# A change to a kernel

A Trainium2 kernel in raw Bass. Each change is traced through the code before it is run; then its result is given, and at the end why.

## The inputs

From the reference program:

~~~python
D_MODEL = 1024
BATCH = 1
SEQ = 512
DEPTH = 1
N_META = 16
BLOCK = 128
META_PAD = BLOCK - N_META
HEAD_DIM = 64
SB_HEADS = (D_MODEL // 2) // HEAD_DIM
RWKV_HEADS = (D_MODEL // 2) // HEAD_DIM
SB_WIDTH = SB_HEADS * HEAD_DIM
RWKV_WIDTH = RWKV_HEADS * HEAD_DIM
MIX_WIDTH = SB_WIDTH + RWKV_WIDTH
D_FF = 2816
W_LORA = 32
A_LORA = 32
G_LORA = 96
N_RWKV_COLS = 3 * RWKV_WIDTH + W_LORA + A_LORA + G_LORA
IN_COLS = 3 * SB_WIDTH + N_RWKV_COLS
RMS_EPS = 1e-6
LNX_EPS = 64e-5
GRID_W = 64
A_HEADS = 4
B_HEADS = 8
NA_ROWS_MAX = 8
NA_COLS = 16
C_HEADS = 8
C_KV_HEADS = 2
WINDOW = 128
T5_BUCKETS = 32
T5_MAX_DIST = 128
N_BRANCH = 3
BRANCH_W = 512
A_COLS = 3 * A_HEADS * 2 * HEAD_DIM
B_COLS = 3 * B_HEADS * HEAD_DIM
C_COLS = (C_HEADS + 2 * C_KV_HEADS) * HEAD_DIM
IN_COLS_2 = A_COLS + B_COLS + C_COLS
EPS = 1e-6
NEG = -1e30
_drawn_inputs = setup_inputs
def setup_inputs(seed=0):
    out = dict(first_inputs(seed))
    for name, value in second_inputs(seed + 1).items():
        if name != "x":
            out[name + "_2"] = value
    return out
def setup_inputs(seed=0):
    import zlib
    import numpy as np
    out = dict(_drawn_inputs(seed))
    spreads = {}
    factors = {'ffn1_norm': 4.651,
     'mix_norm': 2.909,
     'rwkv_w_up': 3.522,
     'rwkv_k_k': 20.167,
     'rwkv_k_a': 2.77,
     'rwkv_lnx_w': 21.291,
     'rwkv_lnx_b': 21.362,
     'ffn2_norm': 6.824,
     'lambda_q2_2': 4.614,
     'lambda_k2_2': 175.288,
     'subln_gain_2': 2.885,
     'sink_logits_2': 66.333,
     'norm_ffn2_2': 3.049}
    for name, (base, spread) in spreads.items():
        noise = np.random.default_rng([zlib.crc32(name.encode()), seed]).standard_normal(out[name].shape)
        drawn = base * np.exp(spread * noise) if base else spread * noise
        out[name] = __import__('jax').numpy.asarray(drawn.astype(out[name].dtype))
    for name, factor in factors.items():
        out[name] = (out[name] * factor).astype(out[name].dtype)
    return out
~~~

## The kernel

This version passes the check below. Parts that the changes do not touch are left out, as marked.

~~~python
import itertools
import math
from contextlib import ExitStack
import numpy as np
import concourse.bass as bass
from concourse import mybir
F32 = mybir.dt.float32
F32R = mybir.dt.float32r
ALU = mybir.AluOpType
ACT = mybir.ActivationFunctionType
AX = mybir.AxisListType
D = 1024
DT = D // 128
NM, SEQ = 16, 512
L = NM + SEQ
HALF = L // 2
DFF = 2816
FT = DFF // 128
HD = 64
# ... lines 20 to 23 left out
CH = 64
# ... lines 25 to 31 left out
FRONT = CH - NM
LP = FRONT + L
VECS = {}
def _vec_columns():
    at = 0
    for name, n in [("ffn1_norm", 8), ("mix_norm", 8), ("ffn2_norm", 8), ("final_norm", 8),
                    ("mu", 12), ("mu_wa", 1), ("mu_g", 1), ("w0", 4), ("a0", 4), ("k_k", 4),
                    ("k_a", 4), ("r_k", 4), ("lnx_w", 4), ("lnx_b", 4), ("norm_ffn1_2", 8),
                    ("norm_mix_2", 8), ("norm_ffn2_2", 8), ("final_norm_2", 8), ("subln", 1),
                    ("lq1", 1), ("lk1", 1), ("lq2", 1), ("lk2", 1)]:
        VECS[name] = at
        at += n
    return at
# ... lines 45 to 51 stand in the diff
    + [f"level_{b}" for b in LEVELS])}
C_RESET = C_CHUNK + 64 * len(CHUNK)
NCONST = C_RESET + L
def shape_constants():
    c = np.zeros((128, NCONST), np.float32)
    p, f = np.arange(128)[:, None], np.arange(128)[None, :]
    def put(name, m):
        c[:, CONSTS[name]:CONSTS[name] + 128] = m
# ... lines 60 to 65 stand in the diff
    s, t = p % CH, np.arange(CH)[None, :]
    put_chunk("neg_strict", np.where(s < t, -1.0, 0.0))
    put_chunk("strict", s < t)
    for name in ("incl", "incl_again"):
        put_chunk(name, s <= t)
    put_chunk("first_t", np.where((s // 2 == t // 2) & (s % 2 == 1) & (t % 2 == 0), -1.0, 0.0))
    put_chunk("first_u", np.where((s // 2 == t // 2) & (s % 2 == 0) & (t % 2 == 1), -1.0, 0.0))
    for name in ("ident", "ident_again"):
# ... lines 74 to 76 left out
    reset = np.ones(L, np.float32)
# ... lines 78 to 117 left out
def unit_places(dram):
    return {name: i for i, (name, _) in enumerate(weight_plan(dram))}
SEMAPHORES = (
    ["load", "cst", "eps", "small", "gate_up", "rows", "stored"]
    + [f"x{k}" for k in range(DT)] + [f"w_in{i}" for i in range(NR)]
    + ["w_hi", "w_lo", "w_used",
       "n_hi", "n_lo", "sq", "acc", "rsum", "root", "inv", "spread", "rt",
       "scaled", "silu", "h1", "h2", "h_hi", "h_lo", "added", "w_added", "normed",
       "qk", "v_out", "raw0", "sh_raw", "sh_diff", "sh_mix", "tanh",
       "sb_ends", "sb_z", "sb_keep", "sb_scan", "sb_diff", "sb_turn", "sb_pt", "sb_val", "sb_copy", "a_neg",
       "kn", "lora", "sig", "asig", "ksq", "lw", "ran", "dec", "dinv", "knorm", "am", "kp", "rk", "rkb", "kroot",
       "ends", "chi", "rho", "bonus", "guard", "rec", "kk", "kappa", "kap", "beta",
       "cleared", "scored", "nb", "xc", "fscored", "turned", "bcv", "t1", "tu", "xv", "vh",
       "lt", "half", "pm", "corner", "ks", "rs", "solved", "sa", "updated", "outs", "grown", "state", "yb",
# ... lines 132 to 145 stand in the diff
    def __init__(self, engine, sems):
        self.engine, self.sems, self.passed = engine, sems, {}
    def wait_ge(self, name, value):
        if value > self.passed.get(name, 0):
            self.passed[name] = value
            self.engine.wait_ge(self.sems[name], value + GOES_ON.get(name, ("", 0))[1])
def taken_in_turn(takes, slots):
    at = {}
    for i, (name, _) in enumerate(takes):
        at[name] = (i % slots, takes[i - slots][1] if i >= slots else ("load", 0))
# ... lines 156 to 239 left out
def build(nc, dram, out):
    ctx = ExitStack()
    with ctx:
        S = {name: ctx.enter_context(nc.semaphore("s_" + name)) for name in SEMAPHORES}
# ... lines 244 to 247 left out
        def place(name, at, *shape, dtype=F32):
            n = -(-int(np.prod(shape)) // 8) * 8
            assert at % 8 == 0 and at + n <= total_cols, (name, at, n, total_cols)
            while name in names:
                name += "_"
            names.add(name)
            t = nc.alloc_sbuf_tensor_at(name, [128, *shape], dtype, offset=base + 4 * at)
            return t[tuple(slice(None) for _ in range(len(shape) + 1))], at + n
        X, at = place("X", 0, DT, L)
        WR, at = place("WR", at, NR, SLOT)
        WH, at = place("WH", at, NSPLIT, SLOT, dtype=F32R)
        WL, at = place("WL", at, NSPLIT, SLOT, dtype=F32R)
        CST, at = place("CST", at, NCONST)
        VEC, at = place("VEC", at, NVEC)
        RT, at = place("RT", at, L)
        TMP, at = place("TMP", at, 4, L)
        SM, at = place("SM", at, 64)
        ENDS, at = place("ENDS", at, 4, 1 + SEQ // CH)
        EPSV = SM[:, 62:64]
        RCOL = SM[:, 56:61]
        AT_N = at
        NHI, at = place("NHI", at, DT, L, dtype=F32R)
        NLO, at = place("NLO", at, DT, L, dtype=F32R)
        FREE = at
        ACC, _ = place("ACC", (total_cols - L) // 8 * 8, L)
        HH, at = place("HH", FREE, FT, L, dtype=F32R)
        HL, at = place("HL", at, FT, L, dtype=F32R)
        PS = ctx.enter_context(nc.psum_tensor("PS", [128, 8, 512], F32))
        bias_rows = nc.dram_tensor("bias_rows", [2, 12, NREL], F32).ap()
        Y, KEEP = place("Y", FREE, DT, L)
        QK, at = place("QK", KEEP, 8, L)
        V, at = place("V", at, 5, 512)
        AT_RKV = at
        GAP = AT_RKV - KEEP
        CHANNELS, at = place("CHANNELS", KEEP, GAP + 12 * LP)
        RKV = CHANNELS[:, GAP:].rearrange("p (a n) -> p a n", a=12)
        WA, at = place("WA", at, L)
        XG, AFTER_XG = place("XG", at, L)
        RAW, _ = place("RAW", AFTER_XG, 2, L + 1)
        LORA, _ = place("LORA", AFTER_XG + 4 * L, 2, 512)
        KEEPS, at = place("KEEPS", AT_N, 4, 1344)
        PROD, at = place("PROD", at, 1344)
        RENEW, at = place("RENEW", at, 1344)
        assert at <= FREE
        AFTER, _ = place("AFTER", AFTER_XG, 1792)
        TURNED = [TMP.rearrange("p a n -> p (a n)")[:, 0:1792], AFTER]
        KAPPA, BETA = (CHANNELS[:, 4 * LP * i:4 * LP * (i + 1)].rearrange("p (a n) -> p a n", a=4) for i in range(2))
        LORA_G, at = place("LORA_G", KEEP + 8 * LP, 512)
# ... lines 296 to 304 stand in the diff
        KAPPA_T, BETA_T = KAPPA[:, :, FRONT:LP], BETA[:, :, FRONT:LP]
        chunk_homes = []
        flat_tmp = TMP.rearrange("p a n -> p (a n)")
        def chunk_home(s, at, small):
            NB, at = place(f"NB{s}", at, 4, 2, CH)
            XC, at = place(f"XC{s}", at, 4, 2, CH)
            TU, at = place(f"TU{s}", at, 2, 4, CH)
            BCV, at = place(f"BCV{s}", at, 3, 4, HD)
            if small is None:
                rest = []
                for name in ("LT", "PM", "VH"):
                    t, at = place(f"{name}{s}", at, 4, CH)
# ... lines 317 to 322 left out
        at = chunk_home(0, AT_N, None)
        at = chunk_home(1, at, None)
        at = chunk_home(2, at, 0)
        assert at <= FREE
        at = chunk_home(3, AFTER_BONUS, 768)
        assert at <= (total_cols - L) // 8 * 8
        RS, SA = (flat_tmp[:, 1536 + 256 * i:1792 + 256 * i].rearrange("p (a n) -> p a n", a=4) for i in range(2))
        STT, _ = place("STT", KEEP + 8 * LP + 1024, 4, HD)
        CEN, at = place("CEN", AFTER_BONUS, 2, L)
        SQ2, at = place("SQ2", at, 2, L)
        MEAN, at = place("MEAN", at, 2, L)
        YHI, _ = place("YHI", KEEP, DT, L, dtype=F32R)
        YLO, _ = place("YLO", AT_RKV, DT, L, dtype=F32R)
        QK2, at = place("QK2", FREE, 22, L)
        VA, at = place("VA", at, 5, 512)
        VB, at = place("VB", at, 5, 512)
        VC, AFTER_V = place("VC", at, 5, 128)
        ROWS, at = place("ROWS", AFTER_V, 2, NREL)
        HOT, at = place("HOT", at, NREL)
        TAB, at = place("TAB", at, 12)
        WIN, at = place("WIN", at, NREL)
        YL, at = place("YL", AFTER_V, 12, SEQ, dtype=F32R)
        VT, _ = place("VT", AFTER_V + 8 * SEQ - 64, 4, L)
        OA, _ = place("OA", AFTER_V + 8 * SEQ, 16, 128)
        VMB, at = place("VMB", at, 6, 128)
        STAT, at = place("STAT", at, 6, 5, 2)
        NSINK, at = place("NSINK", at, NH)
        NORMS, at = place("NORMS", at, 4, 16)
        SQUARED, at = place("SQUARED", at, 128)
# ... lines 352 to 355 left out
        YH, at = place("YH", FREE, 12, SEQ, dtype=F32R)
        MH, at = place("MH", at, DT, SEQ, dtype=F32R)
        ML, at = place("ML", at, DT, SEQ, dtype=F32R)
        assert at <= AFTER_V
        P, at = place("P", AT_N, 6, L)
        PT, at = place("PT", at, 2, 896)
        HANK, at = place("HANK", at, 2, 912)
        BIAS, at = place("BIAS", at, 3, 544)
        assert at <= FREE
        SINK = SM[:, 8:16]
        def cst(name, rows=128, cols=128):
            return CST[0:rows, CONSTS[name]:CONSTS[name] + cols]
        def vec(name, i=0, lo=0, hi=128):
            return VEC[lo:hi, VECS[name] + i:VECS[name] + i + 1]
        def pcols(pair, R, lo=0, hi=128):
# ... lines 371 to 373 left out
        def v2(t):
            return t.rearrange("p (a b) -> p a b", a=2)
        def two(pair):
            return PS[:, 2 * pair:2 * pair + 2, 0:HALF]
# ... lines 378 to 385 left out
        scale = HD ** -0.5
        def ffn_takes(f):
            s = FFN[f][5]
            takes = []
            for m in range(FT):
                takes.append((("gate", f, m), ("scaled", FT * f + m + 1)))
                if m == 0:
                    takes.append((("root", s), ("rt", ROOTS[s])))
                takes.append((("up", f, m), ("h1", FT * f + m + 1)))
            return takes + [(("down", f, m), ("added", DT * f + m + 1)) for m in range(DT)]
        def heads_takes(root, sem):
            first = [(("head", sem, 0), (sem, 1)), (("root", root), ("rt", ROOTS[root]))]
            return first + [(("head", sem, i), (sem, i + 1)) for i in range(1, 8)]
        def qk2_made(i):
# ... lines 400 to 414 stand in the diff
            for name, sem in (("m1", "mean"), ("m2", "sdev"), ("ggate", "fin")):
                takes += [((name, c), (sem, c + 1)) for c in (2 * g, 2 * g + 1)]
        takes += [(("w_out", m), ("w_added", m + 1)) for m in range(DT)]
        takes += ffn_takes(1) + [(("root", 3), ("rt", ROOTS[3]))] + ffn_takes(2)
        takes += heads_takes(5, "qk2") + value_takes("a_v", 5, "v_out2")
        takes += [(("brow", x), ("rowc", 3)) for x in range(2)]
        takes += [(("head", "qk2", i), qk2_made(i)) for i in range(8, 21)]
        takes += [(("b_t", x), ("v_out2", 13)) for x in range(4)]
        takes += [(("head", "qk2", i), qk2_made(i)) for i in range(21, 26)] + value_takes("c_v", 18, "v_out2")
        takes += [(("lam",), ("lam", 3))]
        pair_of.update(taken_in_turn(takes, 4))
        takes = []
# ... lines 427 to 435 left out
        takes = square_tmp(0) + ffn_tmp(0) + square_tmp(1) + [(("shift", i), ("sh_mix", i + 1)) for i in range(14)]
# ... lines 437 to 460 left out
        def pe_product(e, q, pair_name, parts, halves, R, done, ready=None):
# ... lines 462 to 464 left out
            for name, n in parts:
# ... lines 466 to 468 left out
                for k in range(n):
# ... lines 470 to 472 left out
                    cols = slice(k * 128, k * 128 + 128)
# ... lines 474 to 492 left out
        def pe_spread(e, q, s, R):
            pair, _ = pair_of["root", s]
# ... lines 495 to 500 left out
        def act_root(e, q, s, R):
            pair, _ = pair_of["root", s]
# ... lines 503 to 505 left out
            e.activation(RCOL[:, first:5], PS[:, 2 * pair + 1, HALF + first:HALF + 5], ACT.Sqrt, bias=EPSV[:, 0:1],
                         scale=1.0 / D).then_inc(S["root"], 1)
        def act_spread(e, q, s, R):
            pair, _ = pair_of["root", s]
# ... lines 510 to 513 left out
        def dve_root(e, q, s, R):
            first = tiles_in(R)[0][0]
            q.wait_ge("root", s + 1)
            e.reciprocal(RCOL[:, first:5], RCOL[:, first:5]).then_inc(S["inv"], 1)
# ... lines 518 to 523 left out
        def dve_split(e, q, i):
            if i < len(plan):
                w = plan[i][1].shape[1]
                q.wait_ge("w_hi", i + 1)
                e.tensor_tensor(WL[:, i % NSPLIT, 0:w], WR[:, i % NR, 0:w],
                                WH[:, i % NSPLIT, 0:w].bitcast(F32), ALU.subtract).then_inc(S["w_lo"], 1)
        def act_square(e, q, s, k, R):
            if k == 0:
                q.wait_ge("rsum", s)
                e.activation(tcols(ACC, R), tcols(X[:, 0, :], R), ACT.Square).then_inc(S["sq"], 1)
            else:
                slot, free = tmp_of["sq", s, k]
                q.wait_ge(*free)
                e.activation(tcols(TMP[:, slot, :], R), tcols(X[:, k, :], R), ACT.Square).then_inc(S["sq"], 1)
        def pool_squares(e, q, s, R):
            for k in range(1, DT):
                slot, _ = tmp_of["sq", s, k]
                q.wait_ge("sq", DT * s + k + 1)
                q.wait_ge("acc", 7 * s + k - 1)
                e.tensor_tensor(tcols(ACC, R), tcols(ACC, R), tcols(TMP[:, slot, :], R),
                                ALU.add).then_inc(S["acc"], 1)
        def act_gained(e, q, gain, k, R):
            hi, x = tcols(NHI[:, k, :], R), tcols(X[:, k, :], R)
            e.activation(hi, x, ACT.Copy, scale=vec(gain, k)).then_inc(S["n_hi"], 1)
        def dve_gained(e, q, ng, gain, k, R):
            hi, lo, x = (tcols(t[:, k, :], R) for t in (NHI, NLO, X))
            q.wait_ge("n_hi", DT * ng + k + 1)
            e.scalar_tensor_tensor(out=lo, in0=x, scalar=vec(gain, k), in1=hi.bitcast(F32), op0=ALU.mult,
                                   op1=ALU.subtract).then_inc(S["n_lo"], 1)
# ... lines 553 to 566 left out
        def act_ffn(e, q, f, after):
            R, gate, up, down, ng, s = FFN[f]
            for m in range(FT):
                slot, _ = tmp_of["h", f, m]
# ... lines 571 to 586 left out
        def dve_ffn(e, q, f, after):
            R, gate, up, down, ng, s = FFN[f]
            for m in range(FT):
# ... lines 590 to 603 left out
                e.tensor_tensor(tt, tt, pcols(pair_of["up", f, m][0], R), ALU.mult).then_inc(S["h1"], 1)
# ... lines 605 to 607 left out
                e.tensor_tensor(tcols(HL[:, m, :], R), tt, tcols(HH[:, m, :], R).bitcast(F32),
                                ALU.subtract).then_inc(S["h_lo"], 1)
            for m in range(DT):
# ... lines 611 to 613 left out
                e.scalar_tensor_tensor(out=tcols(X[:, m, :], R), in0=pcols(pair_of["down", f, m][0], R), scalar=0.5,
                                       in1=tcols(X[:, m, :], R), op0=ALU.mult, op1=ALU.add).then_inc(S["added"], 1)
# ... lines 616 to 643 left out
        def act_values(e, q, name, cols, dst, s, done):
# ... lines 645 to 649 left out
            for t, (a, n) in enumerate(TOK):
                pair, _ = pair_of[name, t // 2]
                e.activation(dst[0:n, t, :], PS[0:n, 2 * pair + t % 2, 0:cols], ACT.Copy,
                             scale=RCOL[0:n, t:t + 1]).then_inc(S[done], 1)
        def dve_head(e, q, name, sem, i, dst, by, s):
            q.wait_ge("w_used", U[name] + 1)
            q.wait_ge("rt", ROOTS[s])
            e.scalar_tensor_tensor(out=tcols(dst, FULL), in0=pcols(pair_of["head", sem, i][0], FULL), scalar=by,
                                   in1=tcols(RT, FULL), op0=ALU.mult, op1=ALU.mult).then_inc(S[sem], 1)
        def dve_grid_head(e, q, name, i, at, by):
            pair, _ = pair_of["head", "qk2", i]
# ... lines 661 to 689 left out
        def dve_project_1(e, q):
# ... lines 691 to 700 left out
            for i, name in enumerate(shift_1):
                dve_split(e, q, U[name] + 2)
                if i < 12:
                    rows, mu, dst = 128, vec("mu", i), RKV[:, i, FRONT:LP]
                elif i == 12:
                    rows, mu, dst = 64, vec("mu_wa", 0, 0, 64), WA[0:64, :]
                else:
                    rows, mu, dst = 96, vec("mu_g", 0, 0, 96), XG[0:96, :]
# ... lines 709 to 711 left out
                e.tensor_tensor(v2(RAW[0:rows, r, 1:L + 1]), pcols(pair_of["shift", i][0], FULL, 0, rows),
                                tcols(RT[0:rows, :], FULL), ALU.mult).then_inc(S["sh_raw"], 1)
# ... lines 714 to 716 left out
                e.tensor_tensor(TMP[0:rows, slot, :], RAW[0:rows, r, 0:L], RAW[0:rows, r, 1:L + 1],
                                ALU.subtract).then_inc(S["sh_diff"], 1)
                q.wait_ge("sh_diff", i + 1)
                e.scalar_tensor_tensor(out=dst, in0=TMP[0:rows, slot, :], scalar=mu, in1=RAW[0:rows, r, 1:L + 1],
                                       op0=ALU.mult, op1=ALU.add).then_inc(S["sh_mix"], 1)
# ... lines 722 to 732 left out
        def pe_breaking(e, q):
# ... lines 734 to 736 left out
            for kind, p, x, y in sb_order:
                if kind == "z":
                    first = 6 * p + 2 * x
                    q.wait_ge("sb_keep", first - 2)
                    for i, at, a, b in sb_parts[x]:
                        for half in range(2):
                            rows = slice(HD * half, HD * half + HD)
# ... lines 744 to 746 left out
                    for half in range(2):
# ... lines 748 to 750 left out
                        last.then_inc(S["sb_z"], 1)
# ... lines 752 to 775 left out
        def act_breaking(e, q):
            q.wait_ge("sh_mix", 14)
            e.activation(WA[0:32, :], WA[0:32, :], ACT.Tanh).then_inc(S["tanh"], 1)
            e.activation(XG[0:96, :], XG[0:96, :], ACT.Sigmoid).then_inc(S["tanh"], 1)
            for kind, p, x, y in sb_order:
                if kind == "z":
                    for half in range(2):
                        n, h = 6 * p + 2 * x + half, 2 * p + half
                        a, b = sb_spans[x]
                        q.wait_ge("sb_z", n + 1)
                        q.wait_ge("sb_turn", 4 * (h - 3))
                        e.activation(KEEPS[:, h % 4, a:b], PS[:, n % 4, 0:b - a], ACT.Sigmoid,
                                     scale=-1.0).then_inc(S["sb_keep"], 1)
                if kind == "t":
                    n = 8 * p + 4 * x + y
                    w = 128 * len(sb_groups[y])
                    rows, at = (NM, 0) if y == 0 else (128, sb_place[y - 1])
# ... lines 793 to 796 left out
        def dve_breaking(e, q):
# ... lines 798 to 801 left out
            for h in range(NH):
# ... lines 803 to 805 left out
                e.tensor_tensor_scan(PROD[:, ::-1], KEEPS[:, h % 4, ::-1], RENEW[:, ::-1], 0.0, ALU.mult,
                                     ALU.add).then_inc(S["sb_scan"], 1)
# ... lines 808 to 810 left out
                e.tensor_tensor(KEEPS[:, h % 4, 0:1343], PROD[:, 1:1344], PROD[:, 0:1343],
                                ALU.subtract).then_inc(S["sb_diff"], 1)
# ... lines 813 to 816 left out
            e.memset(RENEW, 0.0).then_inc(S["sb_ends"], 1)
            for k, at in enumerate((143, 415, 943, 1343)):
                q.wait_ge("sb_ends", k + 1)
                e.memset(RENEW[:, at:at + 1], 1.0).then_inc(S["sb_ends"], 1)
        def wide(e, pair, lhs, rhs):
# ... lines 822 to 913 stand in the diff
            e.dma_start(LORA[32:64, 1, :], dram["a_up"]).then_inc(S["small"], 16)
            q.wait_ge("sb_copy", 4)
            e.dma_start(LORA_G[0:96, :], dram["g_up"]).then_inc(S["gate_up"], 16)
            e.memset(KAPPA[:, :, 0:FRONT], 0.0).then_inc(S["cleared"], 1)
            q.wait_ge("cleared", 1)
            e.memset(BETA[:, :, 0:FRONT], 0.0).then_inc(S["cleared"], 1)
            q.wait_ge("cleared", 2)
            e.memset(RKV[:, :, 0:FRONT], 0.0).then_inc(S["cleared"], 1)
# ... lines 922 to 941 stand in the diff
        for c, k in mixed_order:
            if k == 0:
                chunk_takes += [(("nb", c), ("nb", c + 1)), (("xc", c), ("xc", c + 1))]
            if k == 1:
                tus += 1
# ... lines 947 to 968 left out
        def chunk_const(name, n=1):
            m = CST[:, CHUNK[name]:CHUNK[name] + CH * n]
            return m.unsqueeze(1).broadcast_to([128, 4, CH * n])
        heads_in_turn = [(p, slice(HD * half, HD * half + HD), slice(HD - HD * half, 2 * HD - HD * half))
                         for p in range(4) for half in range(2)]
        def wide_of_pairs(t):
# ... lines 975 to 982 stand in the diff
                tok = slice(CH * c, CH * c + CH)
                S0 = ST[:, c % 2]
                if k == 0:
                    for name, left, sem in (("nb", BETA, "scored"), ("xc", CHI, "scored")):
                        bank, free = chunk_bank[name, c]
                        q.wait_ge(*free)
                        for p, f, u in heads_in_turn:
                            last = e.matmul(PS[f, bank, 128 * p:128 * p + 128].rearrange("p (w n) -> p w n", w=2),
                                            left[f, p, tok], BOTH[f, :, LP * p + CH * c:LP * p + CH * c + CH],
# ... lines 992 to 1083 left out
        def act_rwkv(e, q):
            for c, k in mixed_order:
# ... lines 1086 to 1102 left out
                if k == 14:
                    q.wait_ge("solved", c + 1)
                    q.wait_ge("outs", c - 1)
                    e.activation(SA, four(chunk_bank["solve", c][0]), ACT.Copy, scale=-1.0).then_inc(S["sa"], 1)
                if k == 15 and c > 0:
                    t0 = NM + CH * (c - 1)
                    q.wait_ge("outs", c)
                    e.activation(Y[:, 4:8, t0:t0 + CH], four(chunk_bank["outs", c][0]), ACT.Copy).then_inc(S["yb"], 1)
        def dve_rwkv(e, q):
            for c, k in mixed_order:
# ... lines 1113 to 1120 left out
                if k == 1:
# ... lines 1122 to 1125 left out
                    e.tensor_tensor(TU, PS[:, bank:bank + 2, 0:256].rearrange("p w (a n) -> p w a n", a=4),
                                    mask.unsqueeze(2).broadcast_to([128, 2, 4, CH]), ALU.mult).then_inc(S["t1"], 1)
                    q.wait_ge("t1", c + 1)
                    ident = CST[:, CHUNK["ident"]:CHUNK["ident"] + CH].unsqueeze(1).broadcast_to([128, 8, CH])
                    both = TU.rearrange("p w a n -> p (w a) n")
                    e.tensor_tensor(both, both, ident, ALU.add).then_inc(S["tu"], 1)
                if 3 <= k < 13 and k % 2 == 0:
# ... lines 1133 to 1136 left out
                    if x < 4:
                        both = TU.rearrange("p w a n -> p w (a n)")
                        e.tensor_tensor(both, both, PS[:, bank:bank + 2, 0:256], ALU.add).then_inc(S["tu"], 1)
                    else:
                        e.tensor_tensor(TU[:, 1], TU[:, 1], four(bank + 1), ALU.add).then_inc(S["tu"], 1)
                if k == 13:
                    q.wait_ge("ks", c + 1)
                    q.wait_ge("vh", c + 1)
                    e.tensor_tensor(RS, four(chunk_bank["ks", c][0]), VH, ALU.add).then_inc(S["rs"], 1)
                if k == 15:
                    q.wait_ge("updated", c + 1)
                    e.tensor_tensor(STT, four(chunk_bank["update", c][0]), ST[:, c % 2], ALU.add).then_inc(S["grown"], 1)
# ... lines 1149 to 1152 left out
        def pool_rwkv(e, q):
            q.wait_ge("rho", 4)
# ... lines 1155 to 1165 left out
        def pe_head_norm(e, q):
            for y, c in steps_6:
                yt = Y[:, 4 + c, NM:L]
                if y == 0:
# ... lines 1170 to 1173 left out
                    across(e, pair, cst("pair_ones"), yt).then_inc(S["m1"], 1)
                if y == 2:
# ... lines 1176 to 1178 left out
                    across(e, pair, cst("pair_ones"), SQ2[:, c % 2, NM:L]).then_inc(S["m2"], 1)
                if y == 4:
# ... lines 1181 to 1183 left out
                    across(e, pair, LORA_G[0:96, 128 * c:128 * c + 128], XG[0:96, NM:L]).then_inc(S["gated"], 1)
        def act_head_norm(e, q):
# ... lines 1186 to 1189 left out
            for y, c in steps_6:
                i, yt = c % 2, Y[:, 4 + c, NM:L]
                if y == 1:
                    q.wait_ge("m1", c + 1)
                    q.wait_ge("fin", c - 1)
                    e.activation(MEAN[:, i, NM:L], PS[:, 2 * pair_of["m1", c][0], 0:SEQ], ACT.Copy,
                                 scale=1.0 / HD).then_inc(S["mean"], 1)
                if y == 2:
                    q.wait_ge("cen", c + 1)
                    e.activation(SQ2[:, i, NM:L], CEN[:, i, NM:L], ACT.Square).then_inc(S["csq"], 1)
                if y == 3:
                    q.wait_ge("m2", c + 1)
                    e.activation(MEAN[:, i, NM:L], PS[:, 2 * pair_of["m2", c][0], 0:SEQ], ACT.Sqrt, bias=EPSV[:, 1:2],
                                 scale=1.0 / HD).then_inc(S["sdev"], 1)
# ... lines 1204 to 1206 left out
        def dve_head_norm(e, q):
            for c in range(4):
                q.wait_ge("y_hi", c + 1)
                e.tensor_tensor(YLO[:, c, NM:L], Y[:, c, NM:L], YHI[:, c, NM:L].bitcast(F32),
                                ALU.subtract).then_inc(S["y_lo"], 1)
            for y, c in steps_6:
                i, yt = c % 2, Y[:, 4 + c, NM:L]
                if y == 2:
                    q.wait_ge("mean", c + 1)
                    e.tensor_tensor(CEN[:, i, NM:L], yt, MEAN[:, i, NM:L], ALU.subtract).then_inc(S["cen"], 1)
                if y == 4:
                    q.wait_ge("sdev", c + 1)
                    e.reciprocal(MEAN[:, i, NM:L], MEAN[:, i, NM:L]).then_inc(S["srec"], 1)
                    q.wait_ge("srec", c + 1)
                    e.scalar_tensor_tensor(out=CEN[:, i, NM:L], in0=CEN[:, i, NM:L], scalar=vec("lnx_w", c),
                                           in1=MEAN[:, i, NM:L], op0=ALU.mult, op1=ALU.mult).then_inc(S["nt1"], 1)
                    q.wait_ge("nt1", c + 1)
                    e.scalar_tensor_tensor(out=CEN[:, i, NM:L], in0=CEN[:, i, NM:L], scalar=vec("lnx_b", c),
                                           in1=BONUS[:, c, NM:L], op0=ALU.add, op1=ALU.add).then_inc(S["nt2"], 1)
                    q.wait_ge("nt2", c + 1)
                    q.wait_ge("gated", c + 1)
                    e.tensor_tensor(yt, CEN[:, i, NM:L], PS[:, 2 * pair_of["ggate", c][0], 0:SEQ], ALU.mult).then_inc(S["fin"], 1)
                if y == 5:
                    q.wait_ge("y_hi", 4 + c + 1)
                    e.tensor_tensor(YLO[:, 4 + c, NM:L], yt, YHI[:, 4 + c, NM:L].bitcast(F32),
                                    ALU.subtract).then_inc(S["y_lo"], 1)
# ... lines 1233 to 1390 left out
        def value_tile(u, x, y):
# ... lines 1392 to 1395 left out
            cols = slice(128 * h + HD * x, 128 * h + HD * x + HD)
# ... lines 1397 to 1399 left out
        def pe_mixers(e, q):
# ... lines 1401 to 1403 left out
            for u, step in mixer_order(units, "PE"):
# ... lines 1405 to 1464 left out
                if step == "scores" and heads:
                    banks = score_banks(u)
                    if kind == "a":
                        for half in range(2):
                            cols = slice(half * HALF, (half + 1) * HALF)
# ... lines 1470 to 1487 left out
        def act_mixers(e, q):
            for u, step in mixer_order(units, "ACT"):
                kind, h, i = u
                heads = kind in ("a", "b", "c")
                if step == "pt" and heads:
# ... lines 1493 to 1496 left out
                    if kind == "c":
                        wide = PT[:, slot, 0:768].rearrange("p (x n) -> p x n", x=2)[:, :, 0:128 * n]
# ... lines 1499 to 1532 left out
        def dve_soft(e, q, u):
# ... lines 1534 to 1538 left out
            if kind == "a":
                strip, loaded = strip_of(u)
                q.wait_ge(*loaded)
                for half in range(2):
                    cols = slice(half * HALF, (half + 1) * HALF)
                    bias = backwards(strip, 527 + 128 * i - half * HALF, [(1, HALF)])
# ... lines 1545 to 1558 left out
            if kind == "c":
# ... lines 1560 to 1563 left out
                for x in range(2):
                    head = 2 * h + x
                    part = parts_of(u, x)[1]
# ... lines 1567 to 1570 left out
                for x in range(2):
                    q.wait_ge("a_min", count["a_min", (u, x)])
                    part = parts_of(u, x)[0]
# ... lines 1574 to 1879 left out
def layout(i):
# ... lines 1881 to 1886 left out
    def put(name, cols):
        vecs[:cols.shape[0], VECS[name]:VECS[name] + cols.shape[1]] = cols
# ... lines 1889 to 1918 left out
    for n, at in (("a", 0), ("b", 1536)):
# ... lines 1920 to 1934 left out
        at = 8 * (first - SEEN[g])
# ... lines 1936 to 1949 left out
~~~

## The check

Each version is built for the chip and then run in the instruction-level simulator with its race detector on. The run must end, and the outputs must be finite and agree with the reference within bounds. A version can fail by a data race, a semaphore race, a deadlock, NaN or inf, wrong values, a read of memory that it has not written, or a refusal by the build. The simulator fills memory that was never written with NaN and refuses most reads of bytes that still belong to an earlier tile. The race detector takes semaphore waits and drains, with what follows from them, as order. Queue order serves between TensorE's matmuls and transposes, except in the row-tile case below; on another engine it does not order a compute instruction's write after an earlier compute instruction's read, whatever the distance. It also counts as data races, when nothing orders them, two engines on one PSUM bank and 32-partition quadrant, reads included; two matmuls from different row tiles of one tiling mode into one bank and quadrant; and two Pool instructions in which different Q7 cores both read or both write the same 16 partitions, the cores being counted from each operand's start partition. A wait on an engine's compute instruction covers its earlier compute instructions. Most reads of SBUF or PSUM bytes last written under another tensor's name are refused, padding included.

## Change 1, to the kernel above

~~~diff
--- before.py
+++ after.py
@@ -45,7 +45,7 @@
 NVEC = _vec_columns()
 LEVELS = [2, 4, 8, 16, 32]
 CONSTS = {name: 128 * i for i, name in enumerate(
-    ["ident", "ones", "pair_ones", "sb_mask"])}
+    ["ident", "ones", "pair_ones", "sb_mask", "head_of", "of_head_0", "of_head_1", "of_head_2", "of_head_3"])}
 C_CHUNK = 128 * len(CONSTS)
 CHUNK = {name: C_CHUNK + 64 * i for i, name in enumerate(
     ["neg_strict", "incl", "strict", "incl_again", "first_t", "first_u", "ident", "ident_again"]
@@ -60,6 +60,9 @@
     put("ident", p == f)
     put("ones", 1)
     put("pair_ones", p // CH == f // CH)
+    put("head_of", f % 32 == 2 * (f // 32) + p // CH)
+    for i in range(4):
+        put(f"of_head_{i}", p % 32 == 2 * i + f // CH)
     put("sb_mask", np.where(f == 127, -NEG, np.where(f < p, 0.0, NEG)))
     def put_chunk(name, m):
         c[:, CHUNK[name]:CHUNK[name] + CH] = m
@@ -132,14 +135,14 @@
        "y_hi", "y_lo",        "rowc", "lam",
               "hank0", "hank1", "rpb0", "rpb1", "rpb2", "bias",
        "v_moved", "v_turn", "a_min", "a_sink", "a_sq", "a_yt", "f_scl"])
-GOES_ON = {"m1": ("lora", 8), "m2": ("knorm", 4), "gated": ("rkb", 4), "a_z": ("sb_z", 24),
+GOES_ON = {"m1": ("lora", 8), "m2": ("knorm", 5), "gated": ("rkb", 4), "a_z": ("sb_z", 24),
            "a_turn": ("sb_turn", 32), "a_val": ("sb_val", 4), "brow": ("xv", 9), "mean": ("sig", 4), "csq": ("asig", 4),
            "sdev": ("ksq", 4), "a_exp": ("sb_keep", 24), "a_sexp": ("tanh", 2), "a_pt": ("sb_pt", 32),
            "vr_root": ("dinv", 4), "g_sig": ("bcv", 18), "m_hi": ("vh", 9),
-           "yh": ("kroot", 4), "cen": ("kn", 4), "srec": ("lw", 4), "nt1": ("ran", 4), "nt2": ("am", 4),
+           "yh": ("kroot", 1), "cen": ("kn", 1), "srec": ("lw", 0), "nt1": ("ran", 4), "nt2": ("am", 4),
            "fin": ("kp", 4), "a_sum": ("sb_scan", 8), "vr_sum": ("sb_diff", 8),
            "a_y": ("rk", 4), "a_den": ("chi", 4), "a_inv": ("rho", 4), "a_scl": ("bonus", 4),
-           "a_nl": ("guard", 4), "vr_inv": ("rec", 4), "yl": ("ends", 8),
+           "a_nl": ("guard", 1), "vr_inv": ("rec", 1), "yl": ("ends", 4),
            "g_scaled": ("nb", 9), "g_prod": ("xc", 9), "g_sum": ("t1", 9), "m_lo": ("rs", 9),
            "qk2": ("qk", 8), "v_out2": ("v_out", 5)}
 class Waits:
@@ -296,9 +299,10 @@
         ST, at = place("ST", at, 2, 4, HD)
         assert at <= AT_RKV
         BOTH = CHANNELS[:, 0:2 * GAP].rearrange("p (w n) -> p w n", w=2)
+        KROOT, _ = place("KROOT", AFTER_XG + 4 * L + 1024, HALF)
         BONUS, AFTER_BONUS = place("BONUS", AFTER_XG, 4, L)
         DEC, at = place("DEC", AT_N, 4, L)
-        T, at = place("T", at, 2, 6, L)
+        T, at = place("T", at, 12, L)
         assert at <= FREE
         RHO, CHI, VV = RKV[:, 0:4, :], RKV[:, 4:8, :], RKV[:, 8:12, :]
         RHO_T, CHI_T, VV_T = (t[:, :, FRONT:LP] for t in (RHO, CHI, VV))
@@ -400,15 +404,16 @@
             return ("qk2", i + 1 + min(max(i - 7, 0), 12))
         def value_takes(name, copies, sem):
             return [((name, x), (sem, copies)) for x in range(3)]
+        prep_order = [("lora", 0, 0), ("lora", 0, 1), ("ss",), ("lora", 1, 0), ("lora", 1, 1), ("ksp", 0), ("lora", 2, 0),
+                      ("lora", 2, 1), ("ksp", 1), ("lora", 3, 0), ("lora", 3, 1), ("ksp", 2), ("ksp", 3), ("bs", 0),
+                      ("bs", 1), ("bs", 2), ("bs", 3)]
+        free_of_prep = {"lora": lambda c, x: (("sig", "asig")[x], c + 1), "ss": lambda: ("kroot", 1),
+                        "ksp": lambda c: ("kk", c + 1), "bs": lambda c: ("bonus", c + 1)}
         pair_of = taken_in_turn(
             ffn_takes(0) + heads_takes(1, "qk") + value_takes("in_v", 5, "v_out")
             + [(("shift", i), ("sh_raw", i + 1)) for i in range(14)], 4)
         takes = []
-        for g in range(2):
-            for c in (2 * g, 2 * g + 1):
-                takes += [(("lora", c, 0), ("sig", c + 1)), (("lora", c, 1), ("asig", c + 1))]
-            takes += [(("ss", c), ("kroot", c + 1)) for c in (2 * g, 2 * g + 1)]
-            takes += [(("bs", c), ("bonus", c + 1)) for c in (2 * g, 2 * g + 1)]
+        takes = [(name, free_of_prep[name[0]](*name[1:])) for name in prep_order]
         pair_of.update(taken_in_turn(takes, 4))
         takes = []
         for g in range(2):
@@ -822,92 +827,92 @@
             for a in range(2):
                 last = e.matmul(PS[:, 2 * pair + a, 0:HALF], lhs, rhs[:, a * HALF:(a + 1) * HALF], start=True, stop=True)
             return last
-        steps_4 = [(y, c) for g in range(2) for y in range(4) for c in (2 * g, 2 * g + 1)]
-        PREP = [[T[:, c % 2, i, :] for i in range(6)] for c in range(4)]
+        PREP = [[*(T[:, 3 * c + i, :] for i in range(3)), TMP[:, c, :]] for c in range(4)]
         def pe_prepare(e, q):
             q.wait_ge("sb_copy", 4)
-            for y, c in steps_4:
-                LW, SIG, KN, INV, SQ, A = PREP[c]
-                cols = slice(128 * c, 128 * c + 128)
-                if y == 0:
-                    q.wait_ge("small", 32)
-                    q.wait_ge("tanh", 1)
-                    for x in range(2):
-                        pair, free = pair_of["lora", c, x]
-                        q.wait_ge(*free)
-                        wide(e, pair, LORA[32 * x:32 * x + 32, x, cols],
-                             WA[32 * x:32 * x + 32, :]).then_inc(S["lora"], 1)
-                if y == 1:
-                    pair, free = pair_of["ss", c]
-                    q.wait_ge(*free)
-                    q.wait_ge("ksq", c + 1)
-                    wide(e, pair, cst("pair_ones"), SQ).then_inc(S["knorm"], 1)
-                if y == 2:
-                    pair, free = pair_of["bs", c]
-                    q.wait_ge(*free)
+            q.wait_ge("small", 32)
+            q.wait_ge("tanh", 1)
+            for name in prep_order:
+                pair, free = pair_of[name]
+                q.wait_ge(*free)
+                if name[0] == "lora":
+                    c, x = name[1:]
+                    wide(e, pair, LORA[32 * x:32 * x + 32, x, 128 * c:128 * c + 128],
+                         WA[32 * x:32 * x + 32, :]).then_inc(S["lora"], 1)
+                if name[0] == "ss":
+                    for k in range(4):
+                        q.wait_ge("ksq", k + 1)
+                        for a in range(2):
+                            last = e.matmul(PS[32 * a:32 * a + 32, 2 * pair, 0:HALF],
+                                            cst("head_of")[:, 32 * k:32 * k + 32],
+                                            TMP[:, k, a * HALF:(a + 1) * HALF], start=k == 0, stop=k == 3)
+                    last.then_inc(S["knorm"], 1)
+                if name[0] == "ksp":
+                    c, = name[1:]
+                    q.wait_ge("rec", 1)
+                    for a in range(2):
+                        rows = slice(32 * a, 32 * a + 8)
+                        last = e.matmul(PS[:, 2 * pair + a, 0:HALF], cst(f"of_head_{c}")[rows, :], KROOT[rows, :],
+                                        start=True, stop=True)
+                    last.then_inc(S["knorm"], 1)
+                if name[0] == "bs":
+                    c, = name[1:]
                     q.wait_ge("rk", c + 1)
                     wide(e, pair, cst("pair_ones"), KAPPA_T[:, c, :]).then_inc(S["rkb"], 1)
         def act_prepare(e, q):
             q.wait_ge("sb_copy", 4)
-            for y, c in steps_4:
-                LW, SIG, KN, INV, SQ, A = PREP[c]
-                if y == 0:
-                    q.wait_ge("beta", c - 1)
-                    q.wait_ge("lora", 2 * c + 1)
-                    e.activation(v2(SIG), two(pair_of["lora", c, 0][0]), ACT.Sigmoid,
-                                 bias=vec("w0", c)).then_inc(S["sig"], 1)
-                    q.wait_ge("lora", 2 * c + 2)
-                    e.activation(v2(A), two(pair_of["lora", c, 1][0]), ACT.Sigmoid,
-                                 bias=vec("a0", c)).then_inc(S["asig"], 1)
-                    q.wait_ge("kn", c + 1)
-                    e.activation(SQ, KN, ACT.Square).then_inc(S["ksq"], 1)
-                if y == 1:
-                    q.wait_ge("ran", c + 1)
-                    e.activation(DEC[:, c, :], SIG, ACT.Exp).then_inc(S["dec"], 1)
-                    e.activation(INV, SIG, ACT.Exp, scale=-1.0).then_inc(S["dinv"], 1)
-                if y == 2:
-                    q.wait_ge("knorm", c + 1)
-                    e.activation(v2(LW), two(pair_of["ss", c][0]), ACT.Sqrt).then_inc(S["kroot"], 1)
+            for c in range(4):
+                e.activation(TMP[:, c, :], CHI_T[:, c, :], ACT.Square, scale=vec("k_k", c)).then_inc(S["ksq"], 1)
+            q.wait_ge("knorm", 1)
+            e.activation(KROOT[0:64, :], PS[0:64, 2 * pair_of["ss",][0], 0:HALF], ACT.Sqrt).then_inc(S["kroot"], 1)
+            for c in range(4):
+                SIG, A, RAN, KN = PREP[c]
+                q.wait_ge("lora", 2 * c + 1)
+                e.activation(v2(SIG), two(pair_of["lora", c, 0][0]), ACT.Sigmoid, bias=vec("w0", c)).then_inc(S["sig"], 1)
+                q.wait_ge("lora", 2 * c + 2)
+                e.activation(v2(A), two(pair_of["lora", c, 1][0]), ACT.Sigmoid, bias=vec("a0", c)).then_inc(S["asig"], 1)
+            q.wait_ge("kn", 1)
+            for c in range(4):
+                SIG, A, RAN, KN = PREP[c]
+                q.wait_ge("asig", c + 1)
+                e.activation(KAPPA_T[:, c, :], A, ACT.Identity, bias=SM[:, 16 + c:17 + c],
+                             scale=vec("k_a", c)).then_inc(S["am"], 1)
+                q.wait_ge("ran", c + 1)
+                e.activation(SIG, RAN, ACT.Exp, scale=math.exp(-0.5)).then_inc(S["dinv"], 1)
+                e.activation(DEC[:, c, :], RAN, ACT.Exp, scale=-math.exp(-0.5)).then_inc(S["dec"], 1)
         def dve_prepare(e, q):
             q.wait_ge("sb_copy", 4)
-            for y, c in steps_4:
-                LW, SIG, KN, INV, SQ, A = PREP[c]
+            e.tensor_scalar(SM[:, 16:20], VEC[:, VECS["k_a"]:VECS["k_a"] + 4], -1.0, 1.0, ALU.mult,
+                            ALU.add).then_inc(S["kn"], 1)
+            q.wait_ge("kroot", 1)
+            e.tensor_scalar(KROOT[0:64, :], KROOT[0:64, :], 1e-12, None, ALU.max).then_inc(S["guard"], 1)
+            q.wait_ge("guard", 1)
+            e.reciprocal(KROOT[0:64, :], KROOT[0:64, :]).then_inc(S["rec"], 1)
+            for c in range(4):
+                SIG, A, RAN, KN = PREP[c]
+                q.wait_ge("sig", c + 1)
+                e.tensor_tensor_scan(RAN, CST[:, C_RESET:C_RESET + L], SIG, 0.0, ALU.mult, ALU.add).then_inc(S["ran"], 1)
+                q.wait_ge("knorm", c + 2)
+                e.scalar_tensor_tensor(out=v2(KN), in0=v2(CHI_T[:, c, :]), scalar=vec("k_k", c),
+                                       in1=two(pair_of["ksp", c][0]), op0=ALU.mult, op1=ALU.mult).then_inc(S["kk"], 1)
+            for c in range(4):
                 part = KAPPA_T[:, c, :]
-                if y == 0:
-                    q.wait_ge("beta", c - 1)
-                    e.tensor_scalar(KN, CHI_T[:, c, :], vec("k_k", c), None, ALU.mult).then_inc(S["kn"], 1)
-                if y == 1:
-                    q.wait_ge("sig", c + 1)
-                    e.tensor_scalar(LW, SIG, -math.exp(-0.5), None, ALU.mult).then_inc(S["lw"], 1)
-                    q.wait_ge("lw", c + 1)
-                    e.tensor_tensor_scan(SIG, CST[:, C_RESET:C_RESET + L], LW, 0.0, ALU.mult,
-                                         ALU.add).then_inc(S["ran"], 1)
-                    q.wait_ge("asig", c + 1)
-                    e.tensor_scalar(part, A, 1.0, vec("k_a", c), ALU.subtract, ALU.mult).then_inc(S["am"], 1)
-                    q.wait_ge("am", c + 1)
-                    e.scalar_tensor_tensor(out=CHI_T[:, c, :], in0=part, scalar=1.0, in1=CHI_T[:, c, :], op0=ALU.add,
-                                           op1=ALU.mult).then_inc(S["kp"], 1)
-                    q.wait_ge("kp", c + 1)
-                    e.scalar_tensor_tensor(out=part, in0=RHO_T[:, c, :], scalar=vec("r_k", c), in1=CHI_T[:, c, :],
-                                           op0=ALU.mult, op1=ALU.mult).then_inc(S["rk"], 1)
-                if y == 2:
-                    q.wait_ge("dec", c + 1)
-                    e.tensor_copy(ENDS[:, c, 0:1], DEC[:, c, NM - 1:NM]).then_inc(S["ends"], 1)
-                    e.tensor_copy(ENDS[:, c, 1:], DEC[:, c, NM + CH - 1:L:CH]).then_inc(S["ends"], 1)
-                    q.wait_ge("dinv", c + 1)
-                    q.wait_ge("rk", c + 1)
-                    e.tensor_tensor(CHI_T[:, c, :], CHI_T[:, c, :], INV, ALU.mult).then_inc(S["chi"], 1)
-                    e.tensor_tensor(RHO_T[:, c, :], RHO_T[:, c, :], DEC[:, c, :], ALU.mult).then_inc(S["rho"], 1)
-                    q.wait_ge("rkb", c + 1)
-                    e.tensor_tensor(v2(BONUS[:, c, :]), v2(VV_T[:, c, :]), two(pair_of["bs", c][0]),
-                                    ALU.mult).then_inc(S["bonus"], 1)
-                if y == 3:
-                    q.wait_ge("kroot", c + 1)
-                    e.tensor_scalar(LW, LW, 1e-12, None, ALU.max).then_inc(S["guard"], 1)
-                    q.wait_ge("guard", c + 1)
-                    e.reciprocal(LW, LW).then_inc(S["rec"], 1)
-                    q.wait_ge("rec", c + 1)
-                    e.tensor_tensor(KN, KN, LW, ALU.mult).then_inc(S["kk"], 1)
+                q.wait_ge("kk", c + 1)
+                q.wait_ge("am", c + 1)
+                e.tensor_tensor(CHI_T[:, c, :], part, CHI_T[:, c, :], ALU.mult).then_inc(S["kp"], 1)
+                q.wait_ge("kp", c + 1)
+                e.scalar_tensor_tensor(out=part, in0=RHO_T[:, c, :], scalar=vec("r_k", c), in1=CHI_T[:, c, :],
+                                       op0=ALU.mult, op1=ALU.mult).then_inc(S["rk"], 1)
+            for c in range(4):
+                SIG, A, RAN, KN = PREP[c]
+                q.wait_ge("dec", c + 1)
+                q.wait_ge("rk", c + 1)
+                e.tensor_tensor(CHI_T[:, c, :], CHI_T[:, c, :], SIG, ALU.mult).then_inc(S["chi"], 1)
+                e.tensor_tensor(RHO_T[:, c, :], RHO_T[:, c, :], DEC[:, c, :], ALU.mult).then_inc(S["rho"], 1)
+                q.wait_ge("rkb", c + 1)
+                e.tensor_tensor(v2(BONUS[:, c, :]), v2(VV_T[:, c, :]), two(pair_of["bs", c][0]),
+                                ALU.mult).then_inc(S["bonus"], 1)
+                e.tensor_copy(ENDS[:, c, :], DEC[:, c, NM - 1:L:CH]).then_inc(S["ends"], 1)
         def pool_prepare(e, q):
             q.wait_ge("sh_mix", 14)
             e.dma_start(LORA[0:32, 0, :], dram["w_up"]).then_inc(S["small"], 16)
@@ -922,20 +927,23 @@
             q.wait_ge("cleared", 3)
             e.memset(ST[:, 0], 0.0).then_inc(S["cleared"], 1)
             q.wait_ge("cleared", 4)
-            for y, c in steps_4:
-                LW, SIG, KN, INV, SQ, A = PREP[c]
-                if y == 3:
-                    q.wait_ge("kk", c + 1)
-                    q.wait_ge("beta", c)
-                    e.tensor_tensor(KAPPA_T[:, c, 1:L], DEC[:, c, 0:L - 1], KN[:, 1:L], ALU.mult).then_inc(S["kappa"], 1)
-                    q.wait_ge("kappa", 3 * c + 1)
-                    e.tensor_copy(KAPPA_T[:, c, 0:1], KN[:, 0:1]).then_inc(S["kappa"], 1)
-                    q.wait_ge("kappa", 3 * c + 2)
-                    e.tensor_copy(KAPPA_T[:, c, NM:L:CH], KN[:, NM:L:CH]).then_inc(S["kappa"], 1)
-                    q.wait_ge("kappa", 3 * c + 3)
-                    e.tensor_tensor(A, A, KN, ALU.mult).then_inc(S["kap"], 1)
-                    q.wait_ge("kap", c + 1)
-                    e.tensor_tensor(BETA_T[:, c, :], A, INV, ALU.mult).then_inc(S["beta"], 1)
+            for c in range(4):
+                SIG, A, RAN, KN = PREP[c]
+                q.wait_ge("kk", c + 1)
+                q.wait_ge("am", c + 1)
+                e.tensor_tensor(A, A, KN, ALU.mult).then_inc(S["kap"], 1)
+            for c in range(4):
+                SIG, A, RAN, KN = PREP[c]
+                q.wait_ge("kap", c + 1)
+                q.wait_ge("dinv", c + 1)
+                e.tensor_tensor(BETA_T[:, c, :], A, SIG, ALU.mult).then_inc(S["beta"], 1)
+                q.wait_ge("dec", c + 1)
+                q.wait_ge("rkb", c + 1)
+                e.tensor_tensor(KAPPA_T[:, c, 1:L], DEC[:, c, 0:L - 1], KN[:, 1:L], ALU.mult).then_inc(S["kappa"], 1)
+                q.wait_ge("kappa", 3 * c + 1)
+                e.tensor_copy(KAPPA_T[:, c, 0:1], KN[:, 0:1]).then_inc(S["kappa"], 1)
+                q.wait_ge("kappa", 3 * c + 2)
+                e.tensor_copy(KAPPA_T[:, c, NM:L:CH], KN[:, NM:L:CH]).then_inc(S["kappa"], 1)
         mixed_order = [(c, r - 4 * c) for r in range(4 * 8 + 16) for c in range(9) if 0 <= r - 4 * c < 16]
         chunk_takes, two_takes, tu_at = [], [], {}
         pm_at, tus = {}, 0
@@ -975,8 +983,8 @@
             return t.rearrange("p a w n -> p a (w n)")
         def pe_rwkv(e, q):
             q.wait_ge("beta", 4)
+            q.wait_ge("kappa", 12)
             q.wait_ge("bonus", 4)
-            q.wait_ge("kk", 4)
             q.wait_ge("cleared", 4)
             for c, k in mixed_order:
                 NB, XC, TU, BCV, LT, PM, VH = chunk_homes[c % 4]
~~~

### Trace

1. The hunks in order.
 - CONSTS grows from 4 to 9 blocks of 128 columns, moving C_CHUNK, C_RESET and NCONST by 640 columns (2560 bytes a partition).
 - `shape_constants` fills head_of and of_head_0..3.
 - GOES_ON offsets: m2 5, yh 1, cen 1, srec 0, a_nl 1, vr_inv 1, yl 4.
 - KROOT is placed at AFTER_XG + 4L + 1024, 264 columns. T becomes 12 slots of L.
 - The PSUM pair order of the prepare phase is rewritten as `prep_order`.
 - The pe, act, dve and pool prepare functions are rewritten. `pe_rwkv` waits on kappa 12 in place of kk 4.

2. Do the GOES_ON offsets match the new totals? knorm: 1 for ss plus 4 ksp = 5, m2 5. kroot: 1, yh 1. kn: 1, cen 1. lw: no increments, srec 0. guard 1, rec 1, ends 4: all match. lora stays 8, ksq 4, ran 4, am 4, kp 4, dinv 4, rk 4, chi 4, rho 4, bonus 4, sig 4, asig 4, rkb 4. The counts agree.

3. Space. T was 2·6·L, now 12·L: the same bytes. CST grows by 640 columns, which shifts every later placement except ACC's. The fixed end is `total_cols - L`, guarded by asserts, and total_cols is in lines left out; 2560 bytes must come from slack at the top. An estimate is possible in part: X 4224, CST before = 512 + 64·len(CHUNK) + 528. SLOT, NR and NSPLIT are left out, so the total cannot be formed. Asserts of the form `at <= FREE` compare with AT_N and do not move.

4. KROOT at AFTER_XG + 4·528 + 1024 = AFTER_XG + 3136. LORA starts at AFTER_XG + 2112 and holds 2·512 = 1024, ending at 3136: no overlap. BONUS covers AFTER_XG to +2112. AFTER (1792) and RAW (1058) end below. chunk_home 3 starts at AFTER_BONUS = +2112 and reaches over KROOT, but its writes come after prepare. QK, V, WA and XG lie below AFTER_XG. KROOT rows 0:64 are written under KROOT by the Sqrt before DVE touches them. Matmul reads use rows 0:8 and 32:40, inside that. LORA_G at KEEP + 8·LP lies in the CHANNELS gap, unchanged.

5. TMP as the square buffer. ACT writes `TMP[:, c, :]` after `q.wait_ge("sb_copy", 4)`. TURNED[0] lives in TMP columns 0..1791; its readers are the breaking stage's transposes or values on PE. The old code wrote T over KEEPS and RENEW behind the same sb_copy wait. sb_copy is the copy of sb_val, whose matmuls read TURNED, so sb_copy 4 covers the last PE read. TMP's slot 3 (columns 1584 to 2111) also held shift data, read by DVE before sh_mix 14, which ACT waited on. CHI_T input: RKV from sh_mix, likewise covered. BONUS overwrites TURNED[1] (AFTER) as before.

6. Matrices. head_of column block k (32k..32k+31): 1 where f%32 == 2k + p//64. So local column 2k + half sums head 2k+half of tile k. Output is 32 partitions, rows 0..7 nonzero, a=0 at partitions 0:32, a=1 at 32:64. of_head_i[rows 32a..32a+7, f] is 1 where p%32 == 2i + f//64, which broadcasts head 2i + half. Unused rows 8..31 come out zero, Sqrt 0, guard 1e-12, reciprocal 1e12, finite and not read. `put` writes 128 columns each; the expressions broadcast to 128×128.

7. PSUM groups of ss: for each k, a=0 and a=1 matmuls with start at k==0 in bank 2·pair. Does start of a=1 clear a=0? The Trainium skill's PSUM page says the zero region is bank × quadrants written; quadrants 0 and 1 differ, so the groups are independent. Both use row groups of all 128 partitions, so no row-tile conflict. Output partitions 32 start column tile 1, legal.

8. ksp matmuls: lhs rows 0:8 to bank 2·pair, rows 32:40 to bank 2·pair+1. These are different row tiles but different banks. K=8 at start partitions 0 and 32 is legal. Do they meet lora matmuls from rows 0:32 or 32:64 in the same bank? lora x=0 uses row tile 0 into both banks of its pair; lora x=1 uses row tile 1. Pair index follows prep_order mod 4: lora00→0, lora01→1, ss→2, lora10→3, lora11→0, ksp0→1, lora20→2, lora21→3, ksp1→0, lora30→1, lora31→2, ksp2→3, ksp3→0, bs0→1, bs1→2, bs2→3, bs3→0. Each reuse waits for the former taker: lora11 waits sig 1; ksp0 asig 1; lora20 kroot 1; lora21 sig 2; ksp1 asig 2; lora30 kk 1; lora31 sig 3; ksp2 asig 3; ksp3 kk 2; bs0 sig 4; bs1 asig 4; bs2 kk 3; bs3 kk 4. Each names its predecessor's reader, so row tiles are separated through it. The first four takes wait ("load", 0), as before; earlier PSUM readers are behind sb_copy on PE.

9. Later PSUM users: the chunk banks rely on `bonus` 4, and PE waits on it. kk and sig precede bonus by DVE and PE chains.

10. Deadlock. PE: lora00, lora01, ss (ACT ksq first, then knorm 1). ACT: four squares, knorm 1, Sqrt, then sig 1 (lora 1). PE lora10 free at once, lora11 needs sig 1, ACT gives. ksp0 needs asig 1 and rec 1: DVE after kroot. lora20, lora21 (sig 2: needs lora 3, issued), ksp1 (asig 2: lora 4), lora30 needs kk 1: DVE c=0 waits sig 1, knorm 2, then kk. lora31 needs sig 3. ksp2 asig 3, ksp3 kk 2, bs0 sig 4 and rk 1. rk 1 needs all four kk, since DVE's second loop follows the first. kk 3 needs knorm 4 (ksp2), kk 4 needs knorm 5 (ksp3): both are before bs. rk needs am, from ACT after asig 4 and kn 1. bs3 needs kk 4. dinv needs ran. Pool: kap, then rkb. No cycle.

11. KN is TMP[:, c] and DVE writes it over the squares read by the ss matmuls; DVE's knorm wait covers that. SIG: slot 3c; DVE's scan reads SIG into RAN (3c+2), ACT then overwrites SIG after ran. ACT writes of SIG, A and RAN follow sb_copy. RAN covers KEEPS/PROD bytes written by DVE itself earlier; PROD and KEEPS reads by DVE have sb_diff completed, on which the PE turn and sb_copy depend. RENEW, read by the scan, likewise; RENEW's memsets belong to one engine that the scan waited on. The DEC region too.

12. Signs. Old LW = -e^{-0.5}·SIG, scan; DEC = exp(scan), INV = exp(-scan). New RAN scans SIG, with DEC scale -e^{-0.5} and INV (in SIG) +e^{-0.5}. Equal by linearity. am: k_a·A + (1-k_a) = 1 + (A-1)k_a; SM[:,16:20] = -k_a+1. kp multiplies. Square with scale k_k equals the old. The guard is now max(sqrt, 1e-12) per head, equal. ENDS slice NM-1:L:CH = 15, 79, ..., 527: 9 columns, the width of ENDS.

13. SM columns 16:20: free? SINK uses 8:16, RCOL 56:61, EPSV 62:64. Reader ACT waits kn 1. No other printed line uses SM 16:20.

14. CHI_T writes: DVE kp rewrites CHI_T[c]. The ACT Square reads of CHI_T precede knorm, waited on by DVE. DVE's own kk reads CHI_T, then kp writes after `kk` c+1. ACT am writes `part`; rk writes `part` after kp, which read part. PE bs reads part; Pool kappa waits rkb. RHO_T write after rk wait. CHI write `chi` after rk. KAPPA_T was over QK bytes with QK readers behind sb_copy. Does KAPPA's FRONT memset meet it? Columns differ. ACT now writes KAPPA_T while BETA and KAPPA overlie QK, whose readers are PE in breaking: done by sb_copy.

15. Pool: A read by ACT's am; Pool kap writes A after am c+1. BETA reads SIG after dinv. Pool's kap of A and KN, same partitions per core. KAPPA copies read KN, written by DVE; kappa copies wait on 3c+1, 3c+2. The next engine waits kappa 12. DEC read by Pool while DVE reads. LORA_G is in BOTH's gap and is outside KAPPA_T. Does DVE rewrite anything Pool reads? No. For c+1, the first kappa writes other columns.

16. KN in TMP stays live until Pool's kappa 12. RS, SA and chunk_home smalls use TMP; the writers there depend on PE's rwkv results, after kappa 12. But homes' first writes (NB0 at AT_N over DEC and T) follow PE too. Pool waits rho 4: its `pool_rwkv` is after its own queue, printed only as `q.wait_ge("rho", 4)`; later waits are left out. DVE's `ends` is now the last, issued after bonus; pool_rwkv reading ENDS under rho 4 is a question. Formerly ends of c came before rho of c on the DVE queue, so rho 4 covered ENDS 8. Now ENDS[:, 3] is written after rho 4 and after bonus 4. The first Pool lines after that wait are 1155 to 1165, left out. Whichever engine reads ENDS (state decay) is reached after PE work gated by bonus 4, not ends 4, unless a wait on `ends` stands. No wait on `ends` in the diff was changed; a leftover `ends` 8 would hang, since only 4 now come (yl adds later). The rewrite would have had to change such a wait, so no reader names ends. A Pool reader, if there is one, could read ENDS under rho 4 alone.

17. Consider that reader: pool_rwkv begins by waiting rho 4, a sign that it scales something by DVE's data, most likely ENDS, with rho as the cover. DVE's order at c=3 is chi, rho, wait rkb 4, bonus, ends. A Pool instruction reading ENDS[:, 3] after rho 4 alone would be unordered with it. If the read sits behind PE's chunk results, those rest on bonus 4, and still not on ends. A DVE chunk step between, such as tu, would cover it because a wait on an engine's compute instruction covers its earlier compute instructions. The step that uses ENDS is at a chunk's end (`grown` feeds the state), and `grown` is a DVE increment after ends; ENDS applied to STT there is covered. VV or RHO scaling at the start reads no ENDS as far as printed. STT times ENDS giving ST is the natural form, since STT is the DVE output awaiting a multiply.

18. Forecast. Equations, PSUM turns and waits close. The riskiest new access is the ENDS write after bonus, closed by `grown`, a later DVE increment, if the state scaling reads STT as its name shows; the ENDS reader itself is left out. The 2560-byte growth against a hidden limit is the second doubt. A pass is the more likely result.

Verdict before the run: it passes the check (chance of passing: 77 in 100).

### Result

The version failed with a data race.

~~~text
RaceCondition: Single-core race (core 0)
WRITE(BCV0_85) without proper synchronization with prior op READ(DEC_80) which is DVE instruction #318, but this WRITE is only synchronized with DVE instructions through #317.
Prior Instruction I-22970 : DVE TensorCopy out=[dt.float32@ENDS_58_set+27:[[36, 128], [1, 9]]] in=[dt.float32@DEC_80_set+1599:[[2112, 128], [64, 9]]]  update:S[s_ends]++1
Current Instruction I-2019 : ACT Activation wait:S[s_turned]>=1 out=[dt.float32@BCV0_85_set:[[768, 128], [1, 512]]] in=[dt.float32@PS_set+1024:[[4096, 128], [1, 512]], 0, 1, 0] func=ActivationFunctionType.Copy  update:S[s_bcv]++1
~~~

## Trying a fix

The prior access is DVE #318, the `ENDS` copy for c = 3: its input offset is 1599 = 3·528 + 15. The current one is ACT's Copy into `BCV0`, ordered only through DVE #317. `DEC` fills columns 0 to 2111 from `AT_N`; `BCV0` starts there at 512·3 = 1536, and the Copy writes 512 columns, so it overlaps `DEC[:, 3]`. ACT waits for turned 1, a PE product, and `pe_rwkv` waits `bonus` 4. Change 1 moved the `ENDS` copy behind the bonus product, which is #317, so nothing on that path covers the copy. The copy must have its increment before the one PE counts. Its former place, before `chi` and `rho`, supplies that and also lets `rho` 4 cover `ENDS` again. The other printed DVE reads of `DEC` precede `bonus`; Pool's precede `kappa` 12.

~~~diff
--- before.py
+++ after.py
@@ -908,4 +908,5 @@
                 q.wait_ge("dec", c + 1)
                 q.wait_ge("rk", c + 1)
+                e.tensor_copy(ENDS[:, c, :], DEC[:, c, NM - 1:L:CH]).then_inc(S["ends"], 1)
                 e.tensor_tensor(CHI_T[:, c, :], CHI_T[:, c, :], SIG, ALU.mult).then_inc(S["chi"], 1)
                 e.tensor_tensor(RHO_T[:, c, :], RHO_T[:, c, :], DEC[:, c, :], ALU.mult).then_inc(S["rho"], 1)
@@ -913,5 +914,4 @@
                 e.tensor_tensor(v2(BONUS[:, c, :]), v2(VV_T[:, c, :]), two(pair_of["bs", c][0]),
                                 ALU.mult).then_inc(S["bonus"], 1)
-                e.tensor_copy(ENDS[:, c, :], DEC[:, c, NM - 1:L:CH]).then_inc(S["ends"], 1)
         def pool_prepare(e, q):
             q.wait_ge("sh_mix", 14)
~~~

With the copy before `chi`, `bonus` 4 covers every DVE read of `DEC`, and PE hands that order on to ACT's `BCV0` write. `rho` 4 covers the `ENDS` writes for Pool. `ends` still totals 4, the `dec` wait still precedes the copy, and no space changes. The risk is a later reuse race or a value error that the stop at this message hid, since the chunk phase had only begun. A pass is likely. Chance of passing: 86 in 100.

The patched version passed the check.

The run confirms that the copy ahead of `chi` closes the reported race and that the check finds no other fault in the patched version; it was not run on a chip. The patch cures the fault and keeps the rest of the change; it gives up the copy's place behind the bonus product. The try says that the copy must have its increment before the one PE counts, which is too strict: a wait for `ends` 4 in `pe_rwkv`, with the copy left where it was, would order the read before the `BCV0` write as well. That turned 1 comes from "a PE product" is a guess: the line that raises it is left out.

## Why change 1 failed

The check takes semaphore waits, and what follows from them, as order, and a wait on an engine's compute instruction covers its earlier compute instructions but never a later one. In the kernel before the change both `ENDS` copies stood before `chi`, `rho` and `bonus`, so the gate of `pe_rwkv` covered their reads.

The Trainium skill's overview calls unsynchronised concurrent access a real hazard. On a chip only timing would protect this nine-element copy; an actual overwrite is not run, and likely rare.

The trace in hindsight. Steps 16 and 17 went wrong. They saw that "ENDS[:, 3] is written after rho 4 and after bonus 4" but asked only who reads ENDS. The copy's input, `DEC[:, c, NM - 1:L:CH]`, was never followed. Step 16 passed over the reuse with "follow PE too", assuming that PE's gates cover every DVE read. Step 18 made the same mistake by naming `grown` as the closing line, which concerns ENDS readers only.

Step 16 is also wrong that NB0 lies over T: NB0 has 512 columns, and T starts 2112 after AT_N. Step 11 counts RAN among ACT's writes, but the DVE scan writes it; this has no part in the failure.

The Pool reader suspected in step 17 stays unsettled: the failing run stopped at the race on DEC, and the patched version writes ENDS before `rho`, so that `rho` 4 covers it again.

To carry over. When an instruction moves past the increment that another engine uses as the gate for a phase, recheck its reads as well as its result: every later write over its inputs must be ordered after the moved instruction, directly or through another engine's waits.
